# A change to a kernel

A Trainium2 kernel in Tile. Each change is traced through the code before it is run; then its result is given, and at the end why.

## The inputs

From the reference program:

~~~python
D_MODEL = 1024
BATCH = 1
SEQ = 256
DEPTH = 2
HEAD_DIM = 64
N_Q_HEADS = 8
N_KV_HEADS = 2
GQA_GROUP = N_Q_HEADS // N_KV_HEADS
ATTN_WIDTH = N_Q_HEADS * HEAD_DIM
KV_WIDTH = N_KV_HEADS * HEAD_DIM
QKV_COLS = ATTN_WIDTH + 2 * KV_WIDTH
CONV_WIDTH = D_MODEL - ATTN_WIDTH
IN_COLS = QKV_COLS + 3 * CONV_WIDTH
D_FF = 2752
BLOCK = 128
WINDOW = 128
N_BUCKETS = 32
MAX_DISTANCE = 128
GRID_W = 64
ROPE_THETA = 10000.0
SHORT_K = 3
HYENA_EMB = 33
HYENA_FILTER_WIDTH = 64
HYENA_MIN_DECAY = math.log(1e-2) / 0.3
HYENA_MAX_DECAY = math.log(1e-2) / 1.5
EPS = 1e-6
NEG_INF = -1e30
N_EVEN = (DEPTH + 1) // 2
N_ODD = DEPTH // 2
DEPTH_2 = 1
MEM_LEN = 256
LRU_WIDTH = 512
LRU_BLOCKS = 8
LRU_BLOCK = LRU_WIDTH // LRU_BLOCKS
CONV_WIDTH_2 = 4
LRU_C = 8.0
MLA_HEADS = 8
QK_NOPE = 64
QK_ROPE = 32
QK_HEAD = QK_NOPE + QK_ROPE
V_DIM = 64
Q_LORA = 256
KV_LORA = 128
MLA_WIDTH = MLA_HEADS * V_DIM
Q_BLOCK = 128
MIX_WIDTH = LRU_WIDTH + MLA_WIDTH
OFF_Y = LRU_WIDTH
MEM_HEADS = 4
def setup_inputs(seed=0):
    out = dict(first_inputs(seed))
    for name, value in second_inputs(seed + 1).items():
        if name != "x":
            out[name + "_2"] = value
    return out
def setup_inputs(seed=0):
    import zlib
    import numpy as np
    out = dict(_drawn_inputs(seed))
    spreads = {}
    factors = {'rel_table': 3.23,
     'norm_g': 3.282,
     'a_qk_g': 8.0,
     'a_sink': 8.0,
     'b_conv_b': 7.248,
     'c_qk_g': 8.0,
     'd_conv_b': 4.168,
     'd_f_b1': 4.389,
     'd_f_b2': 4.673,
     'd_f_b3': 3.906,
     'd_f_freq': 7.364,
     'lru_b_a_2': 64.0,
     'lru_b_i_2': 64.0,
     'q_a_norm_2': 2.679,
     'mla_q_norm_2': 3.827,
     'mla_k_norm_2': 2.885,
     'mem_attn_norm_2': 8.0,
     'mem_norm_2': 8.0,
     'mem_q_norm_2': 8.0,
     'mem_k_norm_2': 8.0,
     'ffn_conv_b_2': 64.0,
     'lru_conv_b_2': 3.65,
     'lru_out_norm_2': 4.334,
     'mla_out_norm_2': 4.944,
     'ffn_norm_2': 8.0}
    for name, (base, spread) in spreads.items():
        noise = np.random.default_rng([zlib.crc32(name.encode()), seed]).standard_normal(out[name].shape)
        drawn = base * np.exp(spread * noise) if base else spread * noise
        out[name] = __import__('jax').numpy.asarray(drawn.astype(out[name].dtype))
    for name, factor in factors.items():
        out[name] = (out[name] * factor).astype(out[name].dtype)
    return out
~~~

## The kernel

This version passes the check below. Parts that the changes do not touch are left out, as marked.

~~~python
import math
from contextlib import ExitStack
import numpy as np
import concourse.bass as bass
import concourse.bacc as bacc
import concourse.tile as tile
from concourse import mybir
from concourse.bass_utils import run_bass_kernel_spmd
F32 = mybir.dt.float32
F32R = mybir.dt.float32r
I32 = mybir.dt.int32
AF = mybir.ActivationFunctionType
# ... lines 13 to 16 left out
P = 128
T = 256
EPS = 1e-6
D = 1024
DFF = 2752
NEG = -1e30
MAGIC = 12582912.0
TWO_PI = 2.0 * math.pi
PI_LO = 3.1415925
# ... lines 26 to 39 left out
NVEC = _o
MATS = ["ident", "ones", "onesb", "blk64", "rotm", "hsel", "rotc"]
MOFF = {n: i * P for i, n in enumerate(MATS)}
def _shape_constants():
# ... lines 44 to 73 left out
    mat = np.concatenate([mats[n] for n in MATS], axis=1)
    t = np.arange(T)
    row, col = (t // 64).astype(f32), (t % 64).astype(f32)
    half = 32
    inv = (f32(10000.0) ** (-np.arange(0, half, 2, dtype=f32) / f32(half))).astype(f32)
    ang = np.concatenate([row[:, None] * inv, col[:, None] * inv], axis=1)
# ... lines 80 to 91 left out
    L = T
    tt = np.linspace(0.0, 1.0, L, dtype=f32)[:, None]
    w = f32(2.0 * math.pi / L) * np.arange(L, dtype=f32)[:, None]
    fr = np.linspace(1e-4, 15, 16, dtype=f32)[None, :]
    fw = (fr * w).astype(np.float64)
    z = np.concatenate([tt, np.cos(fw).astype(f32), -np.sin(fw).astype(f32)], axis=1)
    zT = np.ascontiguousarray(z.T)
    deltas = np.abs(np.linspace(math.log(1e-2) / 0.3, math.log(1e-2) / 1.5, 512, dtype=f32))
    decay = np.exp((-tt * deltas).astype(np.float64)).astype(f32)
# ... lines 101 to 119 left out
        "mat": mat, "sel5": sel5.reshape(10, -1), "sel6": sel6.reshape(8, -1), "rope": rope, "onehot": onehot, "zT": zT, "decay": tiles(decay),
        "dftf": tiles(fwd), "dftb": tiles(bwd), "dftg": tiles(G),
    }
M_SECS = [1, 0, 2, 4, 3, 5, 7, 6, 8]
def _pack(inp):
    f32 = np.float32
    out = {}
    def slabs(w):
        k, n = w.shape
        return w.reshape(k // P, P, n // P, P).transpose(2, 1, 0, 3).reshape(n // P, P, k // P * P)
# ... lines 130 to 135 left out
    def nk_stream(w):
        k, n = w.shape
        kp = -(-k // P) * P
# ... lines 139 to 144 left out
    def ffn(w1, w3, w2):
        a, b = slabs(w1[:, :2688]), slabs(w3[:, :2688])
        tail = slabs(np.concatenate([w1[:, 2688:], w3[:, 2688:]], axis=1))
        return [pairs(a, b), tail, nk_stream(w2)]
    hq = np.concatenate([np.r_[j * 64:(j + 1) * 64, (j + 4) * 64:(j + 5) * 64] for j in range(4)])
    eo = np.r_[0:64:2, 1:64:2]
    hq_eo = np.concatenate([np.r_[j * 64 + eo, (j + 4) * 64 + eo] for j in range(4)])
# ... lines 152 to 159 stand in the diff
        wi = w_in[l]
        if l == 0:
            ws.append(slabs(np.concatenate([wi[:, :512][:, hq], wi[:, 512:768]], axis=1)))
            u = slabs(wi[:, 768:])
            ws.append(u.reshape(3, 4, P, 1024)[[1, 2, 0]].transpose(1, 0, 2, 3).reshape(12, P, 1024))
# ... lines 165 to 180 left out
    ukv = np.concatenate([ukv[:, :, :64].reshape(128, 512), ukv[:, :, 64:].reshape(128, 512)], axis=1)
    bl = list(uq.reshape(2, P, 6, P).transpose(2, 0, 1, 3).reshape(12, P, P))
# ... lines 183 to 188 stand in the diff
    ws.append(nk_stream(inp["w_mem_o_2"][0]))
    up = slabs(inp["w_up_2"][0])
    ws.append(pairs(up[:22], up[22:]))
    ws.append(nk_stream(inp["w_down_2"][0]))
    out["wst"] = np.concatenate(ws)
# ... lines 194 to 207 left out
    qn, kn = inp["mla_q_norm_2"][0], inp["mla_k_norm_2"][0]
# ... lines 209 to 244 left out
    for gi, nm in enumerate(("lru_w_a_2", "lru_w_i_2")):
# ... lines 246 to 252 left out
def _body(tc, ins, out, ctx, dbg=None):
# ... lines 254 to 256 left out
    NW, NM = wst.shape[0], mst.shape[0]
    LOOK, NRAW, NHL = 3, 6, 5
    const = ctx.enter_context(tc.tile_pool(name="const", bufs=1))
    rawp = ctx.enter_context(tc.tile_pool(name="raw", bufs=NRAW))
    hlp = ctx.enter_context(tc.tile_pool(name="hl", bufs=NHL))
    tmp = ctx.enter_context(tc.tile_pool(name="tmp", bufs=2))
# ... lines 263 to 266 left out
    def tl(pool, shape, dt=F32, tag=None, bufs=None):
        uid[0] += 1
        kw = {} if bufs is None else {"bufs": bufs}
        return pool.tile(shape, dt, tag=tag or f"u{uid[0]}", name=f"{tag or 'u'}_{uid[0]}", **kw)
    def bank(tag):
        return tl(psp, [P, 512], tag=tag, bufs=PS_BUFS[tag])
    def bank2(tag):
        return bank(tag).rearrange("p (a b) -> p a b", a=2)
    vec = tl(const, [P, NVEC], tag="vec")
    mat = tl(const, [P, 6 * P], tag="mat")
# ... lines 277 to 288 stand in the diff
        o = VOFF[name][0] + i
        return vec[:, o:o + n]
    ident, ones, onesb, blk64, rotm, hsel = (mat[:, i * P:(i + 1) * P] for i in range(6))
    def tok(t):
        return slice(t * P, (t + 1) * P)
    running, starts = [], []
    def spawn(g):
        try:
            next(g)
            running.append(g)
        except StopIteration:
            pass
        return g
    def tick():
        for g in list(running):
            try:
                next(g)
            except StopIteration:
                running.remove(g)
        for g in starts[:]:
            starts.remove(g)
            spawn(g)
    def alive(gens):
        return any(g in running or g in starts for g in gens)
    def flush(*gens):
# ... lines 314 to 324 stand in the diff
            order.append(("m", mi))
            mi += 1
            credit -= 1.0
    raws, his, hls = {}, {}, {}
    pos = {"dma": 0, "hi": 0, "lo": 0}
    m_done = [0]
    def dma_to(n):
        while pos["dma"] < min(n, len(order)):
            kind, i = order[pos["dma"]]
            t = tl(rawp, [P, 1024], tag="raw")
            nc.sync.dma_start(t, wst[i] if kind == "w" else mst[i])
            raws[pos["dma"]] = t
            pos["dma"] += 1
# ... lines 338 to 346 left out
    def prep_one():
        i = pos["lo"]
        hi_to(i + 1)
        kind, j = order[i]
        t = raws.pop(i)
        if kind == "w":
            h = his.pop(i)
            lo = tl(hlp, [P, 1024], F32R, tag="lo")
            dve.tensor_tensor(lo, t, h.bitcast(F32), ALU.subtract)
            hls[j] = (h, lo)
        else:
            l, r = divmod(j, 72)
            c = M_SECS[r // 8] * 8 + r % 8
            dve.tensor_tensor_reduce(
                out=t, in0=t, in1=condb, scale=1.0, scalar=V("b_mod", l * 72 + c),
                op0=ALU.mult, op1=ALU.add, accum_out=mods[l][:, c:c + 1])
            m_done[0] = j + 1
        pos["lo"] += 1
        dma_to(pos["lo"] + NRAW)
# ... lines 366 to 368 left out
    def prep_w(i):
        i = min(i, NW - 1)
        while pos["lo"] <= wpos["w", i]:
            prep_one()
# ... lines 373 to 383 left out
        h, lo = w
        pe.matmul(ps, h, mh, start=first, stop=False)
        pe.matmul(ps, h, ml, start=False, stop=False)
        pe.matmul(ps, lo, mh, start=False, stop=last)
    def blk(i, c):
        h, lo = hls[i]
        return h[:, c * P:(c + 1) * P], lo[:, c * P:(c + 1) * P]
    def slab_mms(n, mh, ml, cols, done, first=None):
        def run(i, ps, ks):
            for k in ks:
                mm3(ps[:, :cols], blk(i, k), mh[:, k, :cols], ml[:, k, :cols], k == 0, k == 7)
        s = 0
        if first is not None:
            two = []
            for j in range(2):
                i, ps = take(), bank("mm")
                two.append((i, ps))
                run(i, ps, range(4))
                tick()
                run(i, ps, range(4, 7))
                tick()
                if j == 0:
                    f = spawn(first())
            for i, ps in two:
                run(i, ps, (7,))
            flush(f)
            for j, (i, ps) in enumerate(two):
                hls.pop(i)
                spawn(done(j, ps))
                tick()
            s = 2
        while s < n:
            i, ps = take(), bank("mm")
            run(i, ps, range(4))
            tick()
            run(i, ps, range(4, 8))
            hls.pop(i)
            spawn(done(s, ps))
            tick()
            s += 1
    def block_mms(nt, kt, mh, ml, done, ready=None):
# ... lines 425 to 444 left out
    def rs_a(r, v, ps, width):
        act.activation(r, ps, AF.Sqrt, scale=1.0 / width, bias=epst)
        dve.tensor_scalar(v, ps, 1.0 / width, EPS, ALU.mult, ALU.add)
    def rs_b(r, v):
        dve.reciprocal(r, r)
        dve.scalar_tensor_tensor(v, r, -0.5, v, ALU.mult, ALU.mult)
        dve.tensor_tensor(v, v, r, ALU.mult)
        dve.scalar_tensor_tensor(r, v, 1.5, r, ALU.add, ALU.mult)
    def rs_full(acc, width, dst):
        n = len(acc)
        ps = bank("misc")
        for tt in range(2):
            for i, a in enumerate(acc):
                pe.matmul(ps[:, tt:tt + 1], a[:, tok(tt)], ones[:, 0:1], start=(i == 0), stop=(i == n - 1))
        r = tl(tmp, [P, 2], tag="rs_r")
        v = tl(tmp, [P, 2], tag="rs_v")
        rs_a(r, v, ps[:, 0:2], width)
        yield
        rs_b(r, v)
        yield
        ps = bank("misc")
# ... lines 466 to 495 stand in the diff
        s = (3 * i + 1) * 8
        dve.scalar_tensor_tensor(a, mods[l][:, s:s + 8], 1.0, V("norm_g", (l * 3 + i) * 8, 8), ALU.add, ALU.mult)
        return a
# ... lines 499 to 507 left out
    def residual(n, ps, gate, nxt):
        if gate is None:
            dve.tensor_tensor(x[:, n], ps[:, :T], x[:, n], ALU.add)
        else:
# ... lines 512 to 521 stand in the diff
        act.activation(b, ps[:, T:T + 1], AF.Copy)
        return b
    def ffn(l, i, nxt):
        with tc.tile_pool(name=f"ffn{l}{i}", bufs=2) as sp:
# ... lines 526 to 529 left out
            st = {}
            def done(s, ps):
                b = bias(sp, ps)
                t = scaled(sp, ps, f"t{s % 2}")
                yield
                j, pr = s // 2, slice(0, P)
                if s == 42:
                    pr = slice(0, 64)
                    sl = tl(sp, [P, T], tag="s")
                    act.activation(sl[pr], t[pr], AF.Silu, bias=b[pr])
                    h3 = tl(sp, [P, T], tag="t1")
                    act.activation(h3[pr], t[64:], AF.Identity, bias=b[64:])
                    yield
                    g = tl(sp, [P, T], tag="g")
                    dve.tensor_tensor(g[pr], sl[pr], h3[pr], ALU.mult)
                elif s % 2 == 0:
                    sl = tl(sp, [P, T], tag="s")
                    act.activation(sl, t, AF.Silu, bias=b)
                    st[j] = sl
                    return
                else:
                    g = tl(sp, [P, T], tag="g")
                    dve.scalar_tensor_tensor(g, t, b, st.pop(j), ALU.add, ALU.mult)
                yield
# ... lines 554 to 559 stand in the diff
            block_mms(8, 22, gh, gl, lambda n, ps: residual(n, ps, gate, True), ready=20)
            flush()
    def p_transpose(sp, p0, p1, flip=False):
        ps = bank2("tr")
# ... lines 564 to 573 left out
    def v_transpose(src, dst):
        ps = bank2("misc")
        for kt in range(2):
            pe.transpose(ps[:, kt, :P], src[:, tok(kt)], ident)
        act.activation(dst, ps[:, :, :P], AF.Copy)
    def pv_pair(sp, pr, vn, o0, o1, put, flip=False):
        pts = [p_transpose(sp, pr[:, e, 0], pr[:, e, 1], flip) for e in range(2)]
        yield
        ps = bank("tr")
# ... lines 583 to 589 left out
        pss = [bank2("S"), bank2("S")]
# ... lines 591 to 593 left out
        nm = tl(sp, [P, 2, 2], tag="nm", bufs=3)
# ... lines 595 to 611 left out
    def stagger(gens, gap):
        for g in gens:
            starts.append(g)
            for _ in range(gap):
                yield
    def qk_roots(sp, t5, b5):
        sq = tl(sp, [P, 5, T], tag="pr")
# ... lines 619 to 621 left out
        ps = bank("misc")
        for tt in range(2):
# ... lines 624 to 635 left out
    def spread(ps, r, c0, c1):
        for tt, c in enumerate((c0, c1)):
            pe.matmul(ps[:, tok(tt)], r[:, c:c + 1].to_broadcast([P, P]), ident, start=True, stop=True)
    def rows(sp, r, n):
        ps = bank("misc")
        for tt in range(2):
# ... lines 642 to 645 left out
    def mixer_ab(nxt):
        with tc.tile_pool(name="ab", bufs=2) as sp:
# ... lines 648 to 701 left out
            def attn():
                r = yield from qk_roots(sp, t5, b5)
                g2 = tl(sp, [P, 1], tag="g2")
                dve.tensor_tensor(g2, V("a_qg"), V("a_kg"), ALU.mult)
                pss = []
                for j in (4, 0, 1, 2, 3):
# ... lines 708 to 710 left out
                    if j in (0, 2, 3):
                        yield
                        for j2, p2 in pss:
# ... lines 714 to 716 left out
                            else:
                                for qt in range(2):
                                    dve.scalar_tensor_tensor(
                                        qt4[:, j2, tok(qt)][:, ::-1], t5[:, j2, tok(qt)], b5[:, j2:j2 + 1],
                                        p2[:, tok(qt)], ALU.add, ALU.mult)
                        pss = []
                yield
                yield from stagger([pair(j) for j in range(4)], 2)
            def done(s, ps):
# ... lines 726 to 732 stand in the diff
                    elif s == 5:
                        act.activation(vT, vT, AF.Identity, bias=b5[:, 5:6])
                        yield
                        v_transpose(vT, vn)
                    return
                ct, w = divmod(s - 6, 3)
# ... lines 739 to 771 left out
    def mixer_cd(nxt):
        with tc.tile_pool(name="cd", bufs=2) as sp:
# ... lines 774 to 829 left out
            def hyena():
# ... lines 831 to 856 left out
                for c2 in range(2):
                    ps = bank2("S")
                    for e in range(2):
                        ct = 2 * c2 + e
# ... lines 861 to 864 left out
                    for e in range(2):
                        ct = 2 * c2 + e
                        dve.scalar_tensor_tensor(z4[:, ct], z4[:, ct], V("d_skip", ct), ps[:, e], ALU.mult, ALU.add)
                        st["y", ct] = True
            def done(s, ps):
# ... lines 870 to 876 stand in the diff
                    elif s == 5:
                        act.activation(vT, vT, AF.Identity, bias=b5[:, 5:6])
                        yield
                        v_transpose(vT, vn)
                    return
                if s < 14:
                    ct, w = divmod(s - 6, 2)
                    c = (w + 1) * 4 + ct
                else:
                    ct, w = s - 14, 2
# ... lines 887 to 914 left out
            slab_mms(18, xh, xl, T + 2, done, norm_rstd)
            flush()
            gate = gate_mod(1, 1, 1.0)
            norm_begin(nxt())
            slab_mms(8, mh, ml, T, lambda n, ps: residual(n, ps, gate, True))
            flush()
    def reduce_angle(sp, a, shift):
        p, w = a.shape
        n = tl(sp, [P, w], tag="ra_n")[:p]
        dve.tensor_scalar(n, a, 1.0 / TWO_PI, shift / TWO_PI, ALU.mult, ALU.add)
        dve.tensor_scalar(n, n, MAGIC, None, ALU.add)
        dve.tensor_scalar(n, n, -MAGIC, None, ALU.add)
        c1 = 6.28125
        c2 = int((TWO_PI - c1) * 2 ** 20) / 2 ** 20
        c3 = TWO_PI - c1 - c2
        for c in (c1, c2, c3):
            dve.scalar_tensor_tensor(a, n, -c, a, ALU.mult, ALU.add)
        dve.tensor_scalar(a, a, shift, PI_LO, ALU.add, ALU.min)
        dve.tensor_scalar(a, a, -PI_LO, None, ALU.max)
    def hyena_spectrum(sp):
        fw = [tl(sp, [33, 64]), tl(sp, [64, 64]), tl(sp, [64, 64]), tl(sp, [64, D])]
        zT = tl(sp, [33, T])
        for t, nm in zip([zT] + fw, ("zT", "fw1", "fw2", "fw3", "fw4")):
            nc.gpsimd.dma_start(t, ins[nm])
        dec = tl(sp, [P, 2, 512])
        nc.gpsimd.dma_start(dec, ins["decay"])
        df, db = tl(sp, [P, 2, 512]), tl(sp, [P, 2, 512])
        nc.gpsimd.dma_start(df, ins["dftf"])
        nc.gpsimd.dma_start(db, ins["dftb"])
        yield
        hcur = zT
        for i in range(3):
            ps = bank("S")
            pe.matmul(ps[:64, :T], fw[i], hcur, start=True, stop=True)
            h = tl(sp, [64, T], tag=f"fh{i % 2}", bufs=1)
            dve.tensor_scalar(h, ps[:64, :T], V("f_b", i)[:64], V("f_freq")[:64], ALU.add, ALU.mult)
            reduce_angle(sp, h, 0.0)
            act.activation(h, h, AF.Sin)
            hcur = h
            yield
        kf = tl(sp, [P, 2, 2, 512])
        sq = tl(sp, [P, 2, 2, 512])
        for half in range(2):
            for tt in range(2):
                ps = bank("S")
                pe.matmul(ps, hcur[:, tok(tt)], fw[3][:, half * 512:(half + 1) * 512], start=True, stop=True)
                dve.tensor_tensor(kf[:, half, tt], ps, dec[:, tt], ALU.mult)
                act.activation(sq[:, half, tt], kf[:, half, tt], AF.Square)
            yield
        ps = bank("S")
        for i in range(4):
            half, tt = divmod(i, 2)
            pe.matmul(ps, onesb if (half == 1 and tt == 0) else ones, sq[:, half, tt], start=(i == 0), stop=(i == 3))
        kn, v = tl(sp, [P, 512]), tl(sp, [P, 512])
        rs_a(kn, v, ps, 1.0)
        yield
        rs_b(kn, v)
        yield
        for m in range(4):
            ps = bank("tr")
            for i in range(4):
                half, tt = divmod(i, 2)
                f = df if half == 0 else db
                pe.matmul(ps, f[:, tt, tok(m)], kf[:, half, tt], start=(i == 0), stop=(i == 3))
            yield
            dve.tensor_tensor(kspec[:, m], ps, kn, ALU.mult)
        yield
# ... lines 982 to 1026 stand in the diff
            ml = tl(sp, [P, 8, T], F32R, tag="ml", bufs=1)
            cq = tl(sp, [P, 4, T], tag="cq", bufs=1)
# ... lines 1029 to 1033 left out
            xr = tl(sp, [P, 4, T + 6], tag="xr", bufs=1)
            lru = xr[:, :, 3:T + 3]
            sel = tl(sp, [8, 6 * P], tag="sel", bufs=1)
            nc.gpsimd.dma_start(sel, ins["sel6"])
# ... lines 1038 to 1043 stand in the diff
                    act.activation(sq[:, i], cq[:, i], AF.Square)
                yield
                rq = [tl(sp, [P, T], tag="gy", bufs=4) for _ in range(2)]
                a = spawn(rs_full([sq[:, 0], sq[:, 1]], 256, rq[0]))
                while a in running:
# ... lines 1049 to 1074 left out
            def mla():
# ... lines 1076 to 1097 left out
                def scale(dst, src, gain, r, i):
# ... lines 1099 to 1109 left out
                def rope_k():
                    yield from turn(kr)
                    yield
                    for r in range(2):
                        yield from scale(k6[:, 4 + r], kr, None, rk, 4 + r)
                jobs = [rope_k(), rope_q(0), rope_q(1)]
# ... lines 1116 to 1124 stand in the diff
                def pair(t):
                    def scores(pss):
                        for qt in range(2):
                            for e in range(2):
                                a = slice(64 * e, 64 * e + 64)
                                pe.matmul(pss[e][:, qt], q6[a, t, tok(qt)], k6[a, t], start=True, stop=False)
# ... lines 1131 to 1145 left out
                yield from stagger(gens, 2)
                while alive(gens):
                    yield
                ro = tl(sp, [P, T], tag="r")
                a = spawn(rs_full([acc], 512, ro))
                while a in running:
                    yield
                for t in range(4):
                    dve.scalar_tensor_tensor(q6[:, t], q6[:, t], V("mla_out_norm", t), ro, ALU.mult, ALU.mult)
                    act.activation(mh[:, t], q6[:, t], AF.Copy)
                yield
                for t in range(4):
                    dve.tensor_tensor(ml[:, t], q6[:, t], mh[:, t].bitcast(F32), ALU.subtract)
            def recur():
                for b in range(2):
# ... lines 1161 to 1164 left out
                    for k in range(4):
                        for c, d in cd:
                            ct = 2 * b + c
# ... lines 1168 to 1176 left out
                    rg = tl(sp, [P, 2, 2, T], tag="rg", bufs=1)
                    ig = tl(sp, [P, 2, 2, T], tag="ig", bufs=1)
                    for c, d in cd:
                        ct = 2 * b + c
# ... lines 1181 to 1211 left out
                acc = tl(sp, [P, T], tag="lacc", bufs=1)
# ... lines 1213 to 1215 left out
                for t in range(4):
                    dve.tensor_tensor(lru[:, t], lru[:, t], st["gy", t], ALU.mult)
                    s2 = acc if t == 0 else st["gy", t]
                    act.activation(s2, lru[:, t], AF.Square)
                yield
                for t in range(1, 4):
                    dve.tensor_tensor(acc, acc, st["gy", t], ALU.add)
                ro = tl(sp, [P, T], tag="lro", bufs=1)
                a = spawn(rs_full([acc], 512, ro))
                while a in running:
                    yield
                for t in range(4):
                    dve.scalar_tensor_tensor(lru[:, t], lru[:, t], V("lru_out_norm", t), ro, ALU.mult, ALU.mult)
                    act.activation(mh[:, 4 + t], lru[:, t], AF.Copy)
                yield
                for t in range(4):
# ... lines 1232 to 1243 stand in the diff
            def latent(n, ps):
                if n < 6:
                    act.activation(q6[:, n], ps[:, :T], AF.Copy)
                elif n < 10:
                    act.activation(k6[:, n - 6], ps[:, :T], AF.Copy)
                else:
                    v = tl(sp, [P, T], tag="r")
                    act.activation(v, ps[:, :T], AF.Copy)
                    yield
                    v_transpose(v, vn[:, :, tok(n - 10)])
# ... lines 1254 to 1259 stand in the diff
            for n in range(14):
                kt = 2 if n < 6 else 1
                ps = bank("mm")
# ... lines 1263 to 1271 left out
                if t % 4 == 0 or n >= 10:
                    tick()
            hls.pop(base)
            def done_y(s, ps):
                st["gy", s] = scaled(sp, ps, "gy", bufs=4)
# ... lines 1277 to 1282 stand in the diff
            flush()
    def memory_attention(nxt):
        with tc.tile_pool(name="mema", bufs=2) as sp:
            q4 = tl(sp, [P, 4, T], tag="q4", bufs=1)
            sq = tl(sp, [P, 4, T], tag="sq4", bufs=1)
            oh = tl(sp, [P, 4, T], F32R, tag="oh", bufs=1)
            ol = tl(sp, [P, 4, T], F32R, tag="ol", bufs=1)
            scale = 128 ** -0.5
            def head(h):
# ... lines 1292 to 1311 left out
                nm = tl(sp, [P, 2], tag="nm", bufs=4)
# ... lines 1313 to 1326 left out
                ps = bank("misc")
                for kt in range(2):
# ... lines 1329 to 1335 stand in the diff
                yield from head(s)
            slab_mms(4, xh, xl, T, done, norm_rstd)
            flush()
            norm_begin(nxt)
            block_mms(8, 4, oh, ol, lambda n, ps: residual(n, ps, None, True))
            flush()
    def ffn2():
        with tc.tile_pool(name="ffn2", bufs=2) as sp:
# ... lines 1344 to 1348 left out
            st = {}
            def done(s, ps):
# ... lines 1351 to 1357 stand in the diff
                for tap in (1, 2):
                    yield
                    dve.scalar_tensor_tensor(y, u[:, tap:tap + T], V("ffn_conv_w", 44 * tap + c), y,
                                             ALU.mult, ALU.add)
                yield
                if w == 0:
                    act.activation(y, y, AF.Silu)
                    st[j] = y
                else:
                    dve.tensor_tensor(y, y, st.pop(j), ALU.mult)
                    yield
                    act.activation(gh[:, j], y, AF.Copy)
                    yield
                    dve.tensor_tensor(gl[:, j], y, gh[:, j].bitcast(F32), ALU.subtract)
# ... lines 1372 to 1376 left out
            flush()
    def prologue(sp):
        oneh = tl(sp, [33, 512])
        rt = tl(sp, [33, 8])
# ... lines 1381 to 1389 stand in the diff
        pe.matmul(ps[:8], rt, oneh, start=True, stop=True)
# ... lines 1391 to 1401 stand in the diff
        dve.tensor_scalar(m, m, -MAGIC, None, ALU.add)
        d1, d2 = 25600.0, 136.0
# ... lines 1404 to 1410 stand in the diff
        reduce_angle(sp, a2, math.pi / 2)
        act.activation(rope2[:, 0], a2, AF.Sin)
# ... lines 1413 to 1465 stand in the diff
            if dbg:
                dbg(f"x_{l}_0", x)
            if l == 0:
# ... lines 1469 to 1475 stand in the diff
            if l == 0:
                ffn(l, 1, lambda: gain_mod(1, 0))
# ... lines 1478 to 1485 stand in the diff
        memory_attention(V("ffn_norm", 0, 8))
        if dbg:
            dbg("x_2_1", x)
        ffn2()
        assert cur[0] == NW, (cur, NW)
def _build(arrays, dbg_outs=None):
    nc = bacc.Bacc("TRN2", target_bir_lowering=False, num_devices=1)
    ins = {}
    for name, a in arrays.items():
        ins[name] = nc.dram_tensor(name, a.shape, mybir.dt.from_np(a.dtype), kind="ExternalInput").ap()
    out = nc.dram_tensor("out", (8, P, T), F32, kind="ExternalOutput").ap()
    dbg = None
    if dbg_outs is not None:
        def dbg(name, t):
            d = nc.dram_tensor("dbg_" + name, list(t.shape), F32, kind="ExternalOutput").ap()
            nc.gpsimd.dma_start(d, t)
            dbg_outs.append("dbg_" + name)
# ... lines 1503 to 1506 left out
    inp = {k: np.asarray(v) for k, v in inputs.items()}
# ... lines 1508 to 1512 left out
~~~

## The check

Each version is built for the chip and then run in the instruction-level simulator with its race detector on. The run must end, and the outputs must be finite and agree with the reference within bounds. A version can fail by a data race, a semaphore race, a deadlock, NaN or inf, wrong values, a read of memory that it has not written, or a refusal by the build. The simulator fills memory that was never written with NaN and refuses most reads of bytes that still belong to an earlier tile. Tile gives a tile its slot at its first write; tiles of one tag take their slots in the order in which the code first writes them, while other ready work may be reordered; a deadlock over slots is found when the kernel is built.

## Change 1, to the kernel above

~~~diff
--- before.py
+++ after.py
@@ -152,8 +152,6 @@
     k_eo = np.r_[eo, 64 + eo]
     w_in, w_out = inp["w_in"], inp["w_out"]
     ws = []
-    kv = slabs(inp["w_mem_kv_2"][0])
-    ws += [kv]
     f1, f3, f2 = inp["ffn_w1"], inp["ffn_w3"], inp["ffn_w2"]
     for l in range(2):
         ws += ffn(f1[l, 0], f3[l, 0], f2[l, 0])
@@ -183,6 +181,7 @@
     bl += list(ukv.reshape(P, 8, P).transpose(1, 0, 2))
     ws.append(stream(bl))
     ws.append(slabs(wi[:, 512:1024]))
+    ws.append(slabs(inp["w_mem_kv_2"][0]))
     wo = inp["w_out_2"][0]
     ws.append(slabs(np.concatenate([wo[512:], wo[:512]], axis=0)))
     ws.append(slabs(inp["w_mem_q_2"][0]))
@@ -277,12 +276,12 @@
     x = tl(const, [P, 8, T], tag="x")
     xh = tl(const, [P, 8, T + 2], F32R, tag="xh")
     xl = tl(const, [P, 8, T + 2], F32R, tag="xl")
-    condb = tl(const, [P, D], tag="condb")
     mods = [tl(const, [P, 72], tag=f"mod{l}") for l in range(2)]
     epst = tl(const, [P, 1], tag="epst")
     memk = tl(const, [P, 4, T], tag="memk")
     memv = tl(const, [P, 2, 512], tag="memv")
     clam = tl(const, [P, 8], tag="clam")
+    memg = tl(const, [P, 1], tag="memg")
     rope2 = tl(const, [P, 2, T], tag="rope2")
     fscr = tl(dram, [8, 512], tag="fscr")
     def V(name, i=0, n=1):
@@ -314,11 +313,9 @@
         while alive(gens) if gens else running or starts:
             tick()
     order = []
-    n_start = 8
-    order += [("w", i) for i in range(n_start)]
     order += [("m", i) for i in range(16)]
     mi, credit = 16, 0.0
-    for i in range(n_start, NW):
+    for i in range(NW):
         order.append(("w", i))
         credit += 0.575
         while credit >= 1.0 and mi < NM:
@@ -466,30 +463,34 @@
         for tt in range(2):
             pe.matmul(ps[:, tok(tt)], r[:, tt:tt + 1].to_broadcast([P, P]), ident, start=True, stop=True)
         act.activation(dst, ps[:, :T], AF.Copy)
-    norm = {}
+    class Norm:
+        def __init__(self, A, h, lo):
+            self.A, self.h, self.lo, self.n = A, h, lo, 0
+            self.acc = tl(tmp, [P, T], tag="sqacc")
+        def tile(self, k, src):
+            n, h = self.n, self.h
+            self.n += 1
+            act.activation(h[:, k, :T], src, AF.Copy, scale=self.A[:, k:k + 1])
+            sq = self.acc if n == 0 else tl(tmp, [P, T], tag="sq")
+            act.activation(sq, src, AF.Square)
+            yield
+            dve.scalar_tensor_tensor(self.lo[:, k, :T], src, self.A[:, k:k + 1], h[:, k, :T].bitcast(F32),
+                                     ALU.mult, ALU.subtract)
+            if n:
+                dve.tensor_tensor(self.acc, self.acc, sq, ALU.add)
+        def root(self):
+            self.rstd = tl(tmp, [P, T], tag="rstd")
+            return rs_full([self.acc], D, self.rstd)
+    norm = [None]
     def norm_begin(A):
-        norm["A"] = A
-        norm["acc"] = tl(tmp, [P, T], tag="sqacc")
-        norm["n"] = 0
-    def norm_tile(k, src):
-        A, acc, n = norm["A"], norm["acc"], norm["n"]
-        norm["n"] += 1
-        act.activation(xh[:, k, :T], src[:, k], AF.Copy, scale=A[:, k:k + 1])
-        sq = acc if n == 0 else tl(tmp, [P, T], tag="sq")
-        act.activation(sq, src[:, k], AF.Square)
-        yield
-        dve.scalar_tensor_tensor(xl[:, k, :T], src[:, k], A[:, k:k + 1], xh[:, k, :T].bitcast(F32),
-                                 ALU.mult, ALU.subtract)
-        if n:
-            dve.tensor_tensor(acc, acc, sq, ALU.add)
+        norm[0] = Norm(A, xh, xl)
+    def norm_rstd():
+        return norm[0].root()
     def norm_shift(B):
         h, lo = xh[:, :, T:T + 2], xl[:, :, T:T + 2]
         b = B.unsqueeze(2).to_broadcast([P, 8, 2])
         act.activation(h, b, AF.Copy)
         dve.tensor_tensor(lo, b, h.bitcast(F32), ALU.subtract)
-    def norm_rstd():
-        norm["rstd"] = tl(tmp, [P, T], tag="rstd")
-        return rs_full([norm["acc"]], D, norm["rstd"])
     def gain_mod(l, i):
         need_m(l, 3 * i + 1)
         a = tl(tmp, [P, 8], tag="gainA")
@@ -512,10 +513,10 @@
             dve.scalar_tensor_tensor(x[:, n], ps[:, :T], gate[:, n:n + 1], x[:, n], ALU.mult, ALU.add)
         if nxt:
             yield
-            yield from norm_tile(n, x)
+            yield from norm[0].tile(n, x[:, n])
     def scaled(pool, ps, tag="t", bufs=None):
         t = tl(pool, [P, T], tag=tag, bufs=bufs)
-        dve.tensor_tensor(t, ps[:, :T], norm["rstd"], ALU.mult)
+        dve.tensor_tensor(t, ps[:, :T], norm[0].rstd, ALU.mult)
         return t
     def bias(pool, ps):
         b = tl(pool, [P, 1], tag="b", bufs=6)
@@ -554,6 +555,8 @@
                 act.activation(gh[pr, j], g[pr], AF.Copy)
                 yield
                 dve.tensor_tensor(gl[pr, j], g[pr], gh[pr, j].bitcast(F32), ALU.subtract)
+            if l == 0 and i == 0:
+                starts.append(tables(sp))
             slab_mms(43, xh, xl, T + 2, done, norm_rstd)
             gate = gate_mod(l, 2 * i, 0.5)
             norm_begin(nxt())
@@ -726,7 +729,7 @@
                 if s < 6:
                     act.activation(b5[:, s:s + 1], ps[:, T:T + 1], AF.Copy)
                     t = t5[:, s] if s < 5 else vT
-                    dve.tensor_tensor(t, ps[:, :T], norm["rstd"], ALU.mult)
+                    dve.tensor_tensor(t, ps[:, :T], norm[0].rstd, ALU.mult)
                     yield
                     if s == 4:
                         yield from attn()
@@ -870,7 +873,7 @@
                 if s < 6:
                     act.activation(b5[:, s:s + 1], ps[:, T:T + 1], AF.Copy)
                     t = t5[:, s] if s < 5 else vT
-                    dve.tensor_tensor(t, ps[:, :T], norm["rstd"], ALU.mult)
+                    dve.tensor_tensor(t, ps[:, :T], norm[0].rstd, ALU.mult)
                     yield
                     if s == 4:
                         yield from attn()
@@ -982,45 +985,26 @@
         act.activation(kspec[:, 4], kspec[:, 0], AF.Copy)
         act.activation(kspec[0:1, 4], kspec[0:1, 2], AF.Copy)
         dve.memset(kspec[0:1, 2], 0.0)
-    def memory_kv(sp):
-        memt = tl(sp, [P, 8, T])
-        act.dma_start(memt, ins["mem"])
-        norm_begin(V("mem_norm", 0, 8))
-        for k in range(8):
-            spawn(norm_tile(k, memt))
-            tick()
-        kr = tl(sp, [P, 4, T])
-        sq = tl(sp, [P, 4, T])
-        def keys():
-            ps = bank("misc")
-            for tt in range(2):
-                for h in range(4):
-                    c = tt * 4 + h
-                    pe.matmul(ps[:, c:c + 1], sq[:, h, tok(tt)], ones[:, 0:1], start=True, stop=True)
-            r, v = tl(sp, [P, 8]), tl(sp, [P, 8])
-            rs_a(r, v, ps[:, :8], 128)
-            yield
-            rs_b(r, v)
-            g2 = tl(sp, [P, 1])
-            dve.tensor_tensor(g2, V("mem_qn"), V("mem_kn"), ALU.mult)
-            yield
-            for h in range(4):
-                ps = bank("misc")
-                spread(ps, r, h, 4 + h)
-                yield
-                dve.scalar_tensor_tensor(memk[:, h], kr[:, h], g2, ps[:, :T], ALU.mult, ALU.mult)
-        def done(s, ps):
-            if s < 4:
-                dve.tensor_tensor(kr[:, s], ps[:, :T], norm["rstd"], ALU.mult)
-                yield
-                act.activation(sq[:, s], kr[:, s], AF.Square)
-            else:
-                v = scaled(sp, ps, "v", bufs=2)
-                yield
-                v_transpose(v, memv[:, :, tok(s - 4)])
-        slab_mms(8, xh, xl, T, done, norm_rstd)
-        flush()
-        spawn(keys())
+    def memory_key(sp, h, ps, rstd):
+        dve.tensor_tensor(memk[:, h], ps[:, :T], rstd, ALU.mult)
+        yield
+        sq = tl(sp, [P, T], tag="r")
+        act.activation(sq, memk[:, h], AF.Square)
+        yield
+        ps = bank("misc")
+        for tt in range(2):
+            pe.matmul(ps[:, tt:tt + 1], sq[:, tok(tt)], ones[:, 0:1], start=True, stop=True)
+        r = tl(sp, [P, 2], tag="mk_r")
+        v = tl(sp, [P, 2], tag="mk_v")
+        rs_a(r, v, ps[:, :2], 128)
+        yield
+        rs_b(r, v)
+        yield
+        ps = bank("misc")
+        spread(ps, r, 0, 1)
+        act.activation(sq, ps[:, :T], AF.Copy)
+        yield
+        dve.scalar_tensor_tensor(memk[:, h], memk[:, h], memg, sq, ALU.mult, ALU.mult)
     def hybrid_mixer(nxt):
         with tc.tile_pool(name="hyb", bufs=2) as sp:
             mh = tl(sp, [P, 8, T], F32R, tag="mh", bufs=1)
@@ -1038,6 +1022,15 @@
             dve.memset(xr[:, :, 0:3], 0.0)
             dve.memset(xr[:, :, T + 3:T + 6], 0.0)
             st = {}
+            mem2 = [tl(sp, [P, 4, T], tag=tg, bufs=1) for tg in ("rg", "tv")]
+            for i in range(2):
+                act.dma_start(mem2[i], ins["mem"][:, i * 4 * T:(i + 1) * 4 * T])
+            mnorm = Norm(V("mem_norm", 0, 8), mh, ml)
+            def memory_norm():
+                for k in range(8):
+                    spawn(mnorm.tile(k, mem2[k // 4][:, k % 4]))
+                    yield
+                yield from mnorm.root()
             def norm_c():
                 sq = tl(sp, [P, 6, T], tag="sqq", bufs=1)
                 for i in range(3):
@@ -1116,9 +1109,7 @@
                 for t in range(4):
                     jobs.append(scale(k6[:, t], k6[:, t], V("mla_kn"), rk, t))
                     jobs.append(scale(q6[:, t], q6[:, t], V("mla_qn"), rq, t))
-                for g in jobs:
-                    spawn(g)
-                    yield
+                yield from stagger(jobs, 1)
                 while alive(jobs):
                     yield
                 acc = tl(sp, [P, T], tag="oacc", bufs=1)
@@ -1232,12 +1223,12 @@
                     dve.tensor_tensor(ml[:, 4 + t], lru[:, t], mh[:, 4 + t].bitcast(F32), ALU.subtract)
             def done(s, ps):
                 if s < 4:
-                    dve.tensor_tensor(cq[:, s], ps[:, :T], norm["rstd"], ALU.mult)
+                    dve.tensor_tensor(cq[:, s], ps[:, :T], norm[0].rstd, ALU.mult)
                     yield
                     if s == 3:
                         yield from norm_c()
                 else:
-                    dve.tensor_tensor(xr[:, s - 4, 3:T + 3], ps[:, :T], norm["rstd"], ALU.mult)
+                    dve.tensor_tensor(xr[:, s - 4, 3:T + 3], ps[:, :T], norm[0].rstd, ALU.mult)
                     yield
                     if s == 7:
                         yield from recur()
@@ -1254,6 +1245,7 @@
                     if n == 13:
                         yield
                         yield from mla()
+            starts.append(memory_norm())
             slab_mms(8, xh, xl, T, done, norm_rstd)
             base = None
             t = 0
@@ -1277,6 +1269,15 @@
                 return
                 yield
             slab_mms(4, xh, xl, T, done_y)
+            def done_m(s, ps):
+                if s < 4:
+                    yield from memory_key(sp, s, ps, mnorm.rstd)
+                else:
+                    v = tl(sp, [P, T], tag="mv")
+                    dve.tensor_tensor(v, ps[:, :T], mnorm.rstd, ALU.mult)
+                    yield
+                    v_transpose(v, memv[:, :, tok(s - 4)])
+            slab_mms(8, mh, ml, T, done_m)
             flush()
             norm_begin(nxt)
             slab_mms(8, mh, ml, T, lambda n, ps: residual(n, ps, None, True))
@@ -1329,7 +1330,7 @@
                     pe.matmul(ps[:, :T], memv[:, kt, tok(h)], pt[:, kt], start=(kt == 0), stop=(kt == 1))
                 split(oh[:, h], ol[:, h], ps[:, :T])
             def done(s, ps):
-                dve.tensor_tensor(q4[:, s], ps[:, :T], norm["rstd"], ALU.mult)
+                dve.tensor_tensor(q4[:, s], ps[:, :T], norm[0].rstd, ALU.mult)
                 yield
                 act.activation(sq[:, s], q4[:, s], AF.Square)
                 yield
@@ -1351,7 +1352,7 @@
                 j, w = divmod(s, 2)
                 c = j + 22 * w
                 u = up[s % 4]
-                dve.tensor_tensor(u[:, 1:T + 1], ps[:, :T], norm["rstd"], ALU.mult)
+                dve.tensor_tensor(u[:, 1:T + 1], ps[:, :T], norm[0].rstd, ALU.mult)
                 yield
                 y = tl(sp, [P, T], tag=f"y{w}", bufs=3)
                 act.activation(y, u[:, 0:T], AF.Identity, scale=V("ffn_conv_w", c), bias=V("ffn_conv_b", c))
@@ -1381,9 +1382,6 @@
         nc.gpsimd.dma_start(oneh, ins["onehot"])
         dve.memset(rt, NEG)
         nc.gpsimd.dma_start(rt[:32], ins["rel"])
-        posi = tl(sp, [P, T], I32)
-        nc.gpsimd.dma_start(posi, bass.AP(ins["pos"].tensor, ins["pos"].offset, [[0, P], [1, T]]))
-        nc.gpsimd.dma_start(x, ins["x"])
         act.activation(condb, condb, AF.Silu)
         yield
         ps = bank("misc")
@@ -1391,11 +1389,14 @@
         fs = tl(sp, [8, 512])
         act.activation(fs, ps[:8], AF.Copy, scale=8.0)
         nc.gpsimd.dma_start(fscr, fs)
-        yield
-        ang = tl(sp, [P, T])
+    def tables(sp):
+        posi = tl(sp, [P, T], I32, bufs=1)
+        nc.gpsimd.dma_start(posi, bass.AP(ins["pos"].tensor, ins["pos"].offset, [[0, P], [1, T]]))
+        yield
+        ang = tl(sp, [P, T], bufs=1)
         dve.tensor_copy(ang, posi)
         dve.tensor_scalar(ang, ang, V("inv2"), None, ALU.mult)
-        m = tl(sp, [P, T])
+        m = tl(sp, [P, T], bufs=1)
         big = TWO_PI * 4096.0
         dve.tensor_scalar(m, ang, 1.0 / big, None, ALU.mult)
         dve.tensor_scalar(m, m, MAGIC, None, ALU.add)
@@ -1404,7 +1405,7 @@
         for c in (d1, d2, big - d1 - d2):
             dve.scalar_tensor_tensor(ang, m, -c, ang, ALU.mult, ALU.add)
         yield
-        a2 = tl(sp, [P, T])
+        a2 = tl(sp, [P, T], bufs=1)
         dve.tensor_copy(a2, ang)
         reduce_angle(sp, ang, 0.0)
         yield
@@ -1413,53 +1414,54 @@
         act.activation(rope2[:, 1], ang, AF.Sin)
         yield
         lam = V("lru_lambda", 0, 8)
-        e = tl(sp, [P, 8])
+        e = tl(sp, [P, 8], bufs=1)
         dve.tensor_scalar(e, lam, -1.0, None, ALU.mult)
         dve.tensor_tensor(e, e, lam, ALU.min)
         act.activation(e, e, AF.Exp)
         yield
-        z = tl(sp, [P, 8])
+        z = tl(sp, [P, 8], bufs=1)
         dve.tensor_scalar(z, e, 2.0, None, ALU.add)
         dve.reciprocal(z, z)
         dve.tensor_tensor(z, e, z, ALU.mult)
-        z2 = tl(sp, [P, 8])
+        z2 = tl(sp, [P, 8], bufs=1)
         dve.tensor_tensor(z2, z, z, ALU.mult)
-        s = tl(sp, [P, 8])
+        s = tl(sp, [P, 8], bufs=1)
         dve.memset(s, 2.0 / 17)
         for n in range(7, -1, -1):
             dve.tensor_tensor(s, s, z2, ALU.mult)
             dve.tensor_scalar(s, s, 2.0 / (2 * n + 1), None, ALU.add)
         dve.tensor_tensor(s, s, z, ALU.mult)
-        r = tl(sp, [P, 8])
+        r = tl(sp, [P, 8], bufs=1)
         dve.tensor_scalar(r, lam, -1.0, 0.0, ALU.mult, ALU.max)
         dve.tensor_tensor(s, s, r, ALU.add)
         dve.tensor_scalar(clam, s, -8.0, None, ALU.mult)
+        dve.tensor_tensor(memg, V("mem_qn"), V("mem_kn"), ALU.mult)
     with tc.manual_schedule():
-        dma_to(2)
+        kpool = tc.tile_pool(name="first", bufs=1)
+        kp = kpool.__enter__()
+        kspec = tl(kp, [P, 5, 512], tag="kspec")
+        condb = tl(kp, [P, D], tag="condb")
+        nc.gpsimd.dma_start(condb, bass.AP(ins["c"].tensor, ins["c"].offset, [[0, P], [1, D]]))
         act.dma_start(vec, ins["vec"])
         act.dma_start(mat, ins["mat"][:, :6 * P])
+        act.dma_start(x, ins["x"])
+        dma_to(NRAW)
         dve.memset(epst, EPS)
-        nc.gpsimd.dma_start(condb, bass.AP(ins["c"].tensor, ins["c"].offset, [[0, P], [1, D]]))
-        kpool = tc.tile_pool(name="kspec", bufs=1)
-        kp = kpool.__enter__()
-        kspec = tl(kp, [P, 5, 512], tag="kspec")
         with tc.tile_pool(name="start", bufs=1) as sp:
-            hg = spawn(hyena_spectrum(sp))
-            sg = spawn(prologue(sp))
-            memory_kv(sp)
-            prep_w(n_start)
-            norm_begin(gain_mod(0, 0))
-            for k in range(8):
-                spawn(norm_tile(k, x))
-                tick()
+            spawn(hyena_spectrum(sp))
+            spawn(prologue(sp))
+            for _ in range(16):
+                prep_one()
+                if pos["lo"] % 2 == 0:
+                    tick()
+                if pos["lo"] == 8:
+                    norm_begin(gain_mod(0, 0))
+                if pos["lo"] >= 8 and norm[0].n < 8:
+                    starts.append(norm[0].tile(norm[0].n, x[:, norm[0].n]))
             flush()
             shift_mod(0, 0)
             if dbg:
-                dbg("memk", memk)
-                dbg("memv", memv)
                 dbg("kspec", kspec)
-                dbg("rope2", rope2)
-                dbg("clam", clam)
         for l in range(2):
             ffn(l, 0, lambda: gain_mod(l, 1))
             shift_mod(l, 1)
@@ -1469,7 +1471,6 @@
                 mixer_ab(lambda: gain_mod(l, 2))
             else:
                 mixer_cd(lambda: gain_mod(l, 2))
-                kpool.__exit__(None, None, None)
             shift_mod(l, 2)
             if dbg:
                 dbg(f"x_{l}_1", x)
@@ -1478,8 +1479,12 @@
                 shift_mod(1, 0)
             else:
                 ffn(l, 1, lambda: V("attn_norm", 0, 8))
+                kpool.__exit__(None, None, None)
             if dbg:
                 dbg(f"x_{l}_2", x)
+        if dbg:
+            dbg("rope2", rope2)
+            dbg("clam", clam)
         hybrid_mixer(V("mem_attn_norm", 0, 8))
         if dbg:
             dbg("x_2_0", x)
~~~

### Trace

1. The diff, hunk by hunk.
 - `_pack`: the `w_mem_kv_2` slabs move from the front of `wst` to after the `wi[:, 512:1024]` slabs.
 - Const pool: `condb` leaves, `memg` [P,1] arrives.
 - `order`: the eight leading `w` entries go, so sixteen `m` entries come first.
 - `norm` dict becomes class `Norm`, tags `sqacc`, `sq`, `rstd`; each instance counts in `self.n`.
 - `residual`, `scaled` and the `done` functions read `norm[0]`.
 - `ffn` (0,0) appends `tables(sp)` to `starts`.
 - `memory_kv` becomes `memory_key`, `memory_norm`, `done_m` in the hybrid mixer, using `mh`, `ml` and tags `rg`, `tv`, `r`, `mv`.
 - `mla` staggers its jobs.
 - The prologue loses its position part, which `tables` takes with `bufs=1`.
 - Start: `kspec` and `condb` go into pool `first`; a loop of 16 `prep_one()` calls replaces the old warm-up; `kpool` exits after the last `ffn(1, 1, ...)`.

2. Does the weight order still match consumption? The hybrid now runs `slab_mms(4, ..., done_y)` and then `slab_mms(8, ..., done_m)`. The pack has four slabs from `wi[:, 512:1024]`, eight memory slabs, then `w_out_2`. These agree.

3. Is `condb` freed before its last `m` use? There are two layers of 72 columns, 144 entries. With 16 first and 0.575 per slab, the remaining 128 are listed after about 223 slabs. One FFN takes 42 + 1 + 22 = 65 slabs, and a layer also has its mixer, so two layers exceed 290. The `m` entries are consumed before `kpool.__exit__`, which closes this one.

4. `condb` is loaded by gpsimd DMA, then `act.activation(condb, condb, AF.Silu)` runs in the prologue's first part, which `spawn(prologue(sp))` executes before any `prep_one()`. The first `tensor_tensor_reduce` therefore follows the Silu in code, and Tile orders the tile's accesses.

5. Does `gain_mod(0, 0)` have its columns at `pos["lo"] == 8`? `M_SECS[0]` is 1, so entries 0 to 7 write columns 8 to 15, and `gain_mod` reads `s = (0 + 1) * 8` onward. Eight calls fill exactly these.

6. Which x tiles does the start loop normalise? The lines are `if pos["lo"] % 2 == 0: tick()`, then `starts.append(norm[0].tile(norm[0].n, x[:, norm[0].n]))`. The arguments are evaluated when the generator is created, while `self.n += 1` runs only when its body starts, inside a later `tick()` that calls `spawn`.
 - lo = 8: `tick()` first, then `norm_begin`; n = 0, append tile(0).
 - lo = 9: odd, no tick; n is still 0, append tile(0) again.
 - lo = 10: `tick()` starts both, n becomes 2; append tile(2).
 - lo = 11: no tick, n = 2, append tile(2) again.
 - lo = 12: n becomes 4, append tile(4); lo = 13: tile(4) again.
 - lo = 14: n becomes 6, append tile(6); lo = 15: tile(6) again.
 - lo = 16: `tick()` starts both, n = 8, nothing is appended.
 The k values are 0, 0, 2, 2, 4, 4, 6, 6.

7. Could another tick fall between lo = 8 and lo = 9? The printed `prep_one` body calls `hi_to` and `dma_to`; `dma_to` has no tick, and the body of `hi_to` is left out. Its call preparing `m` entries gives no printed reason to tick. `need_m` is met already at lo = 8, and it comes before the first append anyway. On the printed lines the duplicates stand.

8. Do other writers fill `xh[:, 1, :T]`, and likewise 3, 5 and 7? `xh` and `xl` are fresh const tiles. `shift_mod(0, 0)` presumably reaches `norm_shift`, which writes `xh[:, :, T:T + 2]`, columns 256 and 257 only. The old `memory_kv` had written all eight k of `xh` at the start, but it is removed. So columns 0 to 255 of four k blocks have no writer before the first FFN.

9. The first reader: `ffn(0, 0)` calls `slab_mms(43, xh, xl, T + 2, done, norm_rstd)`. Its `run(i, ps, range(4))` issues `mm3` with `mh[:, 1, :258]`, reading those columns at k = 1. Memory never written holds NaN, so the first `mm` bank gets NaN in columns 0 to 255, which passes through `scaled` and `Silu` to x. The accumulator also counts x blocks 0, 2, 4 and 6 twice, but NaN overtakes that.

10. `tables(sp)`: does it finish before its pool closes? `ffn` ends with `flush()`, which empties `running` and `starts`. `rope2`, `clam` and `memg` are then written before the hybrid reads them.

11. The memory norm in the hybrid: could `mh` be overwritten before `done_m`'s matmuls read it? `recur` writes `mh[:, 4 + t]` and `mla` writes `mh[:, t]` while generators advance by ticks during the memory slabs. Nothing printed makes them wait for those eight slabs. Whether they arrive early depends on yields in left-out lines, so this is a possible wrong-values fault, later than step 9.

12. `sq` has two slots in `tmp`: in `memory_norm`, tile k+1 writes its `sq` in the tick where tile k reads its own, and tile k+2 comes a tick later. Two slots suffice. `rstd` has `norm[0]` and `mnorm` live together, also two.

13. Ranking: step 9 occurs on every schedule and comes first in the run; step 11 is possible and later. The read of never-written bytes shows itself as the NaN with which the simulator fills them, inside a tile that is otherwise partly written, rather than as bytes of an earlier tile. The forecast is NaN from the first FFN on, with a reported unwritten read as the near alternative.

Verdict before the run: it produces NaN or inf (chance of passing: 4 in 100).

### Result

The version read memory that it had not written, or went out of bounds.

~~~text
RuntimeError: Attempt to read data for sbuf tensor xh_4_75 (id: 9) accessed memory that's partially uninitialized
~~~

## Trying a fix

Step 6 found this fault and step 9 its reader: the named tile `xh` (id 9) is only partly written, since k runs 0, 0, 2, 2, 4, 4, 6, 6. The index has to come from `pos["lo"]`. Two neighbouring order slips are mended too: `mnorm.root()` precedes tile 7's add, and step 11's overwrite of `mh`.

~~~diff
--- before.py
+++ after.py
@@ -1031,4 +1031,5 @@
                     spawn(mnorm.tile(k, mem2[k // 4][:, k % 4]))
                     yield
+                yield
                 yield from mnorm.root()
             def norm_c():
@@ -1137,4 +1138,6 @@
                 yield from stagger(gens, 2)
                 while alive(gens):
+                    yield
+                while "mem" not in st:
                     yield
                 ro = tl(sp, [P, T], tag="r")
@@ -1212,4 +1215,6 @@
                 for t in range(1, 4):
                     dve.tensor_tensor(acc, acc, st["gy", t], ALU.add)
+                while "mem" not in st:
+                    yield
                 ro = tl(sp, [P, T], tag="lro", bufs=1)
                 a = spawn(rs_full([acc], 512, ro))
@@ -1279,4 +1284,5 @@
                     v_transpose(v, memv[:, :, tok(s - 4)])
             slab_mms(8, mh, ml, T, done_m)
+            st["mem"] = True
             flush()
             norm_begin(nxt)
@@ -1457,6 +1463,7 @@
                 if pos["lo"] == 8:
                     norm_begin(gain_mod(0, 0))
-                if pos["lo"] >= 8 and norm[0].n < 8:
-                    starts.append(norm[0].tile(norm[0].n, x[:, norm[0].n]))
+                k = pos["lo"] - 8
+                if 0 <= k < 8:
+                    starts.append(norm[0].tile(k, x[:, k]))
             flush()
             shift_mod(0, 0)
~~~

The start now appends k = 0 to 7 once each, and the tick at 16 starts the last two, so `xh` and `xl` are complete before the first FFN. The `mem` flag is set before `flush()`, so neither wait can spin forever, and `mh` keeps the memory operand until its last slab is issued. The remaining risk is a slot deadlock on tag `r`, shared by `memory_key` and `mla`, or a space total resting on left-out lines. Passing is somewhat likelier than not. Chance of passing: 66 in 100.

The patched version passed the check.

The run confirms that k = 0 to 7, once each, gives `xh` every block; no chip run was made. The index did not have to come from `pos["lo"]`: any value that names each block once when the generator is created would do. Step 11 called the overwrite of `mh` only possible, so "step 11's overwrite of `mh`" is a guess at left-out lines. The extra `yield` and the `mem` waits were not tested alone. The waits may order more than needed and give up overlap of the two final gain loops, with their `rs_full`, with the memory slabs.

## Why change 1 failed

The deciding rule is Python's: a generator's arguments are evaluated at creation, its body at `next`. Before the change, `for k in range(8)` supplied the index itself, and `memory_kv` had already filled all eight blocks. A chip would be harmed too (not run): the matmuls would take whatever those bytes held, and the sum of squares would count four blocks twice and omit four.

The trace in hindsight. The cause was found in steps 6 to 9, but the way it shows was not: the forecast was NaN, with a reported unwritten read only as the alternative, and the run stopped at the read itself.

Step 9, "the first `mm` bank gets NaN", is false: the checker refused the `xh` read. Step 13's "shows itself as the NaN" and "forecast is NaN" fall with it.

Step 8 guessed that `shift_mod` "presumably reaches `norm_shift`". Steps 7 and 11 rested partly on left-out lines.

The result settles step 7's doubt, but not step 11's. The patched version guards step 11 with `while "mem" not in st`.

The trace missed that `memory_norm` precedes tile 7 in `running`, so `mnorm.root()` issues its matmuls before tile 7's add. The extra `yield` closes that, since tile 7 ends in the same tick (no run here isolates it).

To carry over. When a loop queues generators whose index comes from a counter that their own bodies advance, list the index at each creation against the ticks that start them. When a warm-up block is replaced, check that every buffer byte that the old one had filled, and that is still read, is written by something before that read.
